# Scratch destination of the squared-sum pass in the layer norms on the Scalar engine, with the final norm given its own buffer

A Trainium2 kernel in raw Bass, reviewed for correctness before it was run.

## The reference

~~~python
import math
import jax, jax.numpy as jnp
from jax import lax
import numpy as np
D_MODEL = 1024
BATCH = 1
SEQ = 256
DEPTH = 2
D_MIX = D_MODEL
D_GROUP = D_MIX // 4
HEAD_DIM = 64
RET_HEADS = D_GROUP // HEAD_DIM
ML_HEADS = D_GROUP // HEAD_DIM
CHUNK = 128
S5_CH = 16
S5_GROUPS = D_GROUP // S5_CH
S5_STATE = 64
HY_ORDER = 2
HY_EMB = 33
HY_BANDS = (HY_EMB - 1) // 2
HY_FFN = 64
HY_FAST_DECAY = 0.3
HY_SLOW_DECAY = 1.5
HY_TARGET = 1e-2
SHORT_CONV = 3
D_FF = 2816
N_EXPERTS = 8
TOP_K = 2
D_FF_EXPERT = 3584
ROPE_BASE = 10000.0
EPS = 1e-5
DN_ALPHA = (2 * DEPTH) ** 0.25
DN_BETA = (8 * DEPTH) ** -0.25
N_DENSE = (DEPTH + 1) // 2
N_MOE = DEPTH // 2
RET_COLS = 4 * D_GROUP
S5_COLS = D_GROUP
HY_COLS = (HY_ORDER + 1) * D_GROUP
ML_COLS = 4 * D_GROUP + 4 * ML_HEADS
D_IN = RET_COLS + S5_COLS + HY_COLS + ML_COLS
kernel_name = "hybrid_parallel_heads_encoder"
def layer_norm(x, w, b):
    xf = x.astype(jnp.float32)
    mu = jnp.mean(xf, -1, keepdims=True)
    var = jnp.mean(jnp.square(xf - mu), -1, keepdims=True)
    y = (xf - mu) * lax.rsqrt(var + EPS) * w.astype(jnp.float32) + b.astype(jnp.float32)
    return y.astype(x.dtype)
def head_norm(h, w):
    mu = jnp.mean(h, -1, keepdims=True)
    var = jnp.mean(jnp.square(h - mu), -1, keepdims=True)
    y = (h - mu) * lax.rsqrt(var + EPS)
    return y.reshape(h.shape[0], h.shape[1], -1) * w.astype(jnp.float32)
def flip(t):
    return t[:, ::-1]
def short_conv(x, w, b):
    L = x.shape[1]
    pad = SHORT_CONV // 2
    xp = jnp.pad(x, ((0, 0), (pad, pad), (0, 0)))
    y = b
    for j in range(SHORT_CONV):
        y = y + xp[:, j:j + L] * w[j]
    return y
def rotary(t):
    L = t.shape[1]
    half = HEAD_DIM // 2
    inv = ROPE_BASE ** (-jnp.arange(half, dtype=jnp.float32) / half)
    ang = jnp.arange(L, dtype=jnp.float32)[:, None] * inv[None, :]
    cos = jnp.cos(ang)[None, :, None, :]
    sin = jnp.sin(ang)[None, :, None, :]
    t1, t2 = t[..., :half], t[..., half:]
    return jnp.concatenate([t1 * cos - t2 * sin, t2 * cos + t1 * sin], -1)
def to_chunks(t):
    B_, L = t.shape[:2]
    t = t.reshape(B_, L // CHUNK, CHUNK, *t.shape[2:])
    return jnp.moveaxis(t, (1, 3), (0, 2))
def from_chunks(t):
    t = jnp.moveaxis(t, (0, 2), (1, 3))
    return t.reshape(t.shape[0], -1, *t.shape[3:])
def retention_scan(q, k, v, log_gamma, include_diag):
    B_, L, H, d = q.shape
    pos = jnp.arange(CHUNK, dtype=jnp.float32)
    lag = pos[:, None] - pos[None, :]
    mask = lag >= 0 if include_diag else lag > 0
    d_in = jnp.where(mask[None], jnp.exp(log_gamma[:, None, None] * jnp.maximum(lag, 0.0)[None]), 0.0)
    q_dec = jnp.exp(log_gamma[:, None] * (pos[None, :] + 1.0))[None, :, :, None]
    k_dec = jnp.exp(log_gamma[:, None] * (CHUNK - 1.0 - pos[None, :]))[None, :, :, None]
    c_dec = jnp.exp(log_gamma * CHUNK)[None, :, None, None]
    def step(state, blk):
        qi, ki, vi = blk
        s = jnp.einsum("bhnd,bhmd->bhnm", qi, ki) * d_in
        out = jnp.einsum("bhnm,bhme->bhne", s, vi) + jnp.einsum("bhnd,bhde->bhne", qi, state) * q_dec
        state = state * c_dec + jnp.einsum("bhmd,bhme->bhde", ki * k_dec, vi)
        return state, out
    state0 = jnp.zeros((B_, H, d, d), jnp.float32)
    _, out = lax.scan(step, state0, (to_chunks(q), to_chunks(k), to_chunks(v)))
    return from_chunks(out)
def retention_mixer(p, gn_w):
    B_, L, _ = p.shape
    q, k, v, g = jnp.split(p.astype(jnp.float32), 4, axis=-1)
    shp = (B_, L, RET_HEADS, HEAD_DIM)
    q = rotary(q.reshape(shp))
    k = rotary(k.reshape(shp)) * HEAD_DIM ** -0.5
    v = v.reshape(shp)
    log_gamma = jnp.log(1.0 - 2.0 ** (-5.0 - jnp.arange(RET_HEADS, dtype=jnp.float32)))
    o = retention_scan(q, k, v, log_gamma, True) + flip(retention_scan(flip(q), flip(k), flip(v), log_gamma, False))
    return jax.nn.silu(g) * head_norm(o, gn_w)
def s5_mixer(u, a_re, a_im, log_dt, b_re, b_im, c_re, c_im, d_skip, w_glu):
    B_, L, _ = u.shape
    f32 = jnp.float32
    uf = u.astype(f32)
    ug = uf.reshape(B_, L, S5_GROUPS, S5_CH)
    a = lax.complex(a_re.astype(f32), a_im.astype(f32))
    delta = jnp.exp(log_dt.astype(f32))[..., None]
    a_bar = jnp.exp(a * delta)
    b = lax.complex(b_re.astype(f32), b_im.astype(f32))
    b_bar = ((a_bar - 1.0) / a)[..., None] * b[None]
    c = lax.complex(c_re.astype(f32), c_im.astype(f32))
    def combine(e1, e2):
        a1, x1 = e1
        a2, x2 = e2
        return a1 * a2, a2 * x1 + x2
    def run(direction, reverse):
        bu = jnp.einsum("gpc,blgc->blgp", b_bar[direction], ug)
        decay = jnp.broadcast_to(a_bar[direction], bu.shape)
        _, states = lax.associative_scan(combine, (decay, bu), reverse=reverse, axis=1)
        return jnp.einsum("gcp,blgp->blgc", c[direction], states).real
    y = (run(0, False) + run(1, True)).reshape(B_, L, D_GROUP) + d_skip.astype(f32) * uf
    z = jax.nn.gelu(y)
    return z * jax.nn.sigmoid(z @ w_glu.astype(f32))
def hyena_filters(L, w1, b1, w2, b2, w3, freq):
    f32 = jnp.float32
    t = jnp.linspace(0.0, 1.0, L, dtype=f32)[:, None]
    w = 2.0 * math.pi * jnp.arange(L, dtype=f32)[:, None] / L
    bands = jnp.linspace(1e-4, HY_BANDS - 1, HY_BANDS, dtype=f32)[None, :]
    z = jnp.concatenate([t, jnp.cos(bands * w), -jnp.sin(bands * w)], axis=-1)
    fr = freq.astype(f32)
    h = jnp.sin(fr * (z @ w1.astype(f32) + b1.astype(f32)))
    h = jnp.sin(fr * (h @ w2.astype(f32) + b2.astype(f32)))
    h = (h @ w3.astype(f32)).reshape(L, HY_ORDER, 2, D_GROUP)
    max_decay = math.log(HY_TARGET) / HY_FAST_DECAY
    min_decay = math.log(HY_TARGET) / HY_SLOW_DECAY
    rates = jnp.abs(jnp.linspace(min_decay, max_decay, D_GROUP, dtype=f32))
    h = h * jnp.exp(-t * rates)[:, None, None, :]
    return h * lax.rsqrt(jnp.sum(jnp.square(h), axis=(0, 2), keepdims=True))
def fft_long_conv(u, h_fwd, h_bwd):
    L = u.shape[1]
    kern = jnp.concatenate([h_fwd, jnp.zeros_like(h_fwd[:1]), h_bwd[:0:-1]], axis=0)
    kf = jnp.fft.rfft(kern, n=2 * L, axis=0)
    uf = jnp.fft.rfft(u, n=2 * L, axis=1)
    return jnp.fft.irfft(uf * kf[None], n=2 * L, axis=1)[:, :L]
def hyena_mixer(p, conv_w, conv_b, w1, b1, w2, b2, w3, freq, bias):
    L = p.shape[1]
    f32 = jnp.float32
    pc = short_conv(p.astype(f32), conv_w.astype(f32), conv_b.astype(f32))
    parts = jnp.split(pc, HY_ORDER + 1, axis=-1)
    filt = hyena_filters(L, w1, b1, w2, b2, w3, freq)
    bias = bias.astype(f32)
    z = parts[0]
    for n in range(HY_ORDER):
        z = parts[n + 1] * (fft_long_conv(z, filt[:, n, 0], filt[:, n, 1]) + z * bias[n])
    return z
def mlstm_scan(q, k, v, log_i, log_f):
    B_, L, H, d = q.shape
    causal = jnp.tril(jnp.ones((CHUNK, CHUNK), bool))
    def step(carry, blk):
        c_mem, n_mem, m_prev = carry
        qi, ki, vi, ii, fi = blk
        a = jnp.cumsum(fi, axis=-1)
        a_end = a[..., -1]
        dmat = jnp.where(causal, a[..., :, None] - a[..., None, :] + ii[..., None, :], -jnp.inf)
        inter = a + m_prev[..., None]
        m_row = jnp.maximum(inter, jnp.max(dmat, -1))
        s = jnp.einsum("bhnd,bhmd->bhnm", qi, ki) * jnp.exp(dmat - m_row[..., None])
        w_inter = jnp.exp(inter - m_row)
        num = jnp.einsum("bhnm,bhme->bhne", s, vi) + w_inter[..., None] * jnp.einsum("bhnd,bhde->bhne", qi, c_mem)
        den = jnp.sum(s, -1) + w_inter * jnp.einsum("bhnd,bhd->bhn", qi, n_mem)
        h = num / jnp.maximum(jnp.abs(den), jnp.exp(-m_row))[..., None]
        g = a_end[..., None] - a + ii
        m_new = jnp.maximum(a_end + m_prev, jnp.max(g, -1))
        wk = jnp.exp(g - m_new[..., None])[..., None] * ki
        carry_decay = jnp.exp(a_end + m_prev - m_new)
        c_mem = carry_decay[..., None, None] * c_mem + jnp.einsum("bhmd,bhme->bhde", wk, vi)
        n_mem = carry_decay[..., None] * n_mem + jnp.sum(wk, axis=2)
        return (c_mem, n_mem, m_new), h
    carry0 = (jnp.zeros((B_, H, d, d), jnp.float32), jnp.zeros((B_, H, d), jnp.float32), jnp.zeros((B_, H), jnp.float32))
    _, h = lax.scan(step, carry0, (to_chunks(q), to_chunks(k), to_chunks(v), to_chunks(log_i), to_chunks(log_f)))
    return from_chunks(h)
def mlstm_mixer(p, conv_w, conv_b, gate_b, gn_w):
    B_, L, _ = p.shape
    f32 = jnp.float32
    pf = p.astype(f32)
    qk, v, o, gates = jnp.split(pf, [2 * D_GROUP, 3 * D_GROUP, 4 * D_GROUP], axis=-1)
    qk = jax.nn.silu(short_conv(qk, conv_w.astype(f32), conv_b.astype(f32)))
    q, k = jnp.split(qk, 2, axis=-1)
    shp = (B_, L, ML_HEADS, HEAD_DIM)
    q = q.reshape(shp)
    k = k.reshape(shp) * HEAD_DIM ** -0.5
    v = v.reshape(shp)
    gates = gates.reshape(B_, L, 4, ML_HEADS) + gate_b.astype(f32)
    i_fw, f_fw, i_bw, f_bw = gates[:, :, 0], gates[:, :, 1], gates[:, :, 2], gates[:, :, 3]
    h_fw = mlstm_scan(q, k, v, i_fw, jax.nn.log_sigmoid(f_fw))
    h_bw = flip(mlstm_scan(flip(q), flip(k), flip(v), flip(i_bw), flip(jax.nn.log_sigmoid(f_bw))))
    return jax.nn.sigmoid(o) * head_norm(h_fw + h_bw, gn_w)
def token_mixer(h, w_in, w_out, ret_gn_w,
                s5_a_re, s5_a_im, s5_log_dt, s5_b_re, s5_b_im, s5_c_re, s5_c_im, s5_d, s5_w_glu,
                hy_conv_w, hy_conv_b, hy_w1, hy_b1, hy_w2, hy_b2, hy_w3, hy_freq, hy_bias,
                ml_conv_w, ml_conv_b, ml_gate_b, ml_gn_w):
    proj = h @ w_in
    p_ret, p_s5, p_hy, p_ml = jnp.split(proj, [RET_COLS, RET_COLS + S5_COLS, RET_COLS + S5_COLS + HY_COLS], axis=-1)
    y = jnp.concatenate([
        retention_mixer(p_ret, ret_gn_w),
        s5_mixer(p_s5, s5_a_re, s5_a_im, s5_log_dt, s5_b_re, s5_b_im, s5_c_re, s5_c_im, s5_d, s5_w_glu),
        hyena_mixer(p_hy, hy_conv_w, hy_conv_b, hy_w1, hy_b1, hy_w2, hy_b2, hy_w3, hy_freq, hy_bias),
        mlstm_mixer(p_ml, ml_conv_w, ml_conv_b, ml_gate_b, ml_gn_w),
    ], axis=-1)
    return y.astype(h.dtype) @ w_out
def swiglu(x, w1, w3, w2):
    return (jax.nn.silu(x @ w1) * (x @ w3)) @ w2
def moe_swiglu(x, router, w1, w3, w2):
    B_, L, D = x.shape
    xt = x.reshape(B_ * L, D)
    logits = (xt @ router).astype(jnp.float32)
    top_val, top_idx = lax.top_k(logits, TOP_K)
    gate = jax.nn.softmax(top_val, axis=-1)
    combine = jnp.einsum("tk,tke->te", gate, jax.nn.one_hot(top_idx, N_EXPERTS, dtype=jnp.float32))
    out = jnp.zeros_like(xt)
    for e in range(N_EXPERTS):
        out = out + combine[:, e:e + 1].astype(x.dtype) * swiglu(xt, w1[e], w3[e], w2[e])
    return out.reshape(B_, L, D)
def setup_inputs(seed: int = 0) -> dict:
    key = jax.random.key(seed)
    ks = iter(jax.random.split(key, 64))
    f32 = jnp.float32
    def nrm(shape, scale):
        return jax.random.normal(next(ks), shape, f32) * scale
    def gain(shape):
        return 1.0 + nrm(shape, 0.02)
    G, P = S5_GROUPS, S5_STATE
    ig = nrm((DEPTH, 2, ML_HEADS), 0.1)
    fg = jnp.linspace(3.0, 6.0, ML_HEADS, dtype=f32) + nrm((DEPTH, 2, ML_HEADS), 0.01)
    return {
        "x": nrm((BATCH, SEQ, D_MODEL), 1.0),
        "ln_in_w": gain((D_MODEL,)),
        "ln_in_b": nrm((D_MODEL,), 0.02),
        "w_in": nrm((DEPTH, D_MODEL, D_IN), D_MODEL ** -0.5),
        "w_out": nrm((DEPTH, D_MIX, D_MODEL), DN_BETA * D_MIX ** -0.5),
        "ret_gn_w": gain((DEPTH, D_GROUP)),
        "s5_a_re": -0.5 + nrm((DEPTH, 2, G, P), 0.01),
        "s5_a_im": math.pi * jnp.arange(P, dtype=f32) + nrm((DEPTH, 2, G, P), 0.01),
        "s5_log_dt": jax.random.uniform(next(ks), (DEPTH, 2, G), f32, math.log(1e-3), math.log(1e-1)),
        "s5_b_re": nrm((DEPTH, G, P, S5_CH), (2 * S5_CH) ** -0.5),
        "s5_b_im": nrm((DEPTH, G, P, S5_CH), (2 * S5_CH) ** -0.5),
        "s5_c_re": nrm((DEPTH, 2, G, S5_CH, P), (2 * P) ** -0.5),
        "s5_c_im": nrm((DEPTH, 2, G, S5_CH, P), (2 * P) ** -0.5),
        "s5_d": nrm((DEPTH, D_GROUP), 1.0),
        "s5_w_glu": nrm((DEPTH, D_GROUP, D_GROUP), D_GROUP ** -0.5),
        "hy_conv_w": nrm((DEPTH, SHORT_CONV, HY_COLS), SHORT_CONV ** -0.5),
        "hy_conv_b": nrm((DEPTH, HY_COLS), 0.02),
        "hy_w1": nrm((DEPTH, HY_EMB, HY_FFN), HY_EMB ** -0.5),
        "hy_b1": nrm((DEPTH, HY_FFN), 0.1),
        "hy_w2": nrm((DEPTH, HY_FFN, HY_FFN), HY_FFN ** -0.5),
        "hy_b2": nrm((DEPTH, HY_FFN), 0.1),
        "hy_w3": nrm((DEPTH, HY_FFN, HY_ORDER * 2 * D_GROUP), HY_FFN ** -0.5),
        "hy_freq": 1.0 + nrm((DEPTH, HY_FFN), 0.01),
        "hy_bias": nrm((DEPTH, HY_ORDER, D_GROUP), 1.0),
        "ml_conv_w": nrm((DEPTH, SHORT_CONV, 2 * D_GROUP), SHORT_CONV ** -0.5),
        "ml_conv_b": nrm((DEPTH, 2 * D_GROUP), 0.02),
        "ml_gate_b": jnp.stack([ig[:, 0], fg[:, 0], ig[:, 1], fg[:, 1]], axis=1),
        "ml_gn_w": gain((DEPTH, D_GROUP)),
        "ln1_w": gain((DEPTH, D_MODEL)),
        "ln1_b": nrm((DEPTH, D_MODEL), 0.02),
        "ln2_w": gain((DEPTH, D_MODEL)),
        "ln2_b": nrm((DEPTH, D_MODEL), 0.02),
        "ffn_w1": nrm((N_DENSE, D_MODEL, D_FF), D_MODEL ** -0.5),
        "ffn_w3": nrm((N_DENSE, D_MODEL, D_FF), D_MODEL ** -0.5),
        "ffn_w2": nrm((N_DENSE, D_FF, D_MODEL), DN_BETA * D_FF ** -0.5),
        "moe_router": nrm((N_MOE, D_MODEL, N_EXPERTS), D_MODEL ** -0.5),
        "moe_w1": nrm((N_MOE, N_EXPERTS, D_MODEL, D_FF_EXPERT), D_MODEL ** -0.5),
        "moe_w3": nrm((N_MOE, N_EXPERTS, D_MODEL, D_FF_EXPERT), D_MODEL ** -0.5),
        "moe_w2": nrm((N_MOE, N_EXPERTS, D_FF_EXPERT, D_MODEL), DN_BETA * D_FF_EXPERT ** -0.5),
    }
def reference(x, ln_in_w, ln_in_b, w_in, w_out, ret_gn_w,
              s5_a_re, s5_a_im, s5_log_dt, s5_b_re, s5_b_im, s5_c_re, s5_c_im, s5_d, s5_w_glu,
              hy_conv_w, hy_conv_b, hy_w1, hy_b1, hy_w2, hy_b2, hy_w3, hy_freq, hy_bias,
              ml_conv_w, ml_conv_b, ml_gate_b, ml_gn_w,
              ln1_w, ln1_b, ln2_w, ln2_b,
              ffn_w1, ffn_w3, ffn_w2, moe_router, moe_w1, moe_w3, moe_w2):
    h = layer_norm(x, ln_in_w, ln_in_b)
    for l in range(DEPTH):
        mix = token_mixer(h, w_in[l], w_out[l], ret_gn_w[l],
                          s5_a_re[l], s5_a_im[l], s5_log_dt[l], s5_b_re[l], s5_b_im[l],
                          s5_c_re[l], s5_c_im[l], s5_d[l], s5_w_glu[l],
                          hy_conv_w[l], hy_conv_b[l], hy_w1[l], hy_b1[l], hy_w2[l], hy_b2[l],
                          hy_w3[l], hy_freq[l], hy_bias[l],
                          ml_conv_w[l], ml_conv_b[l], ml_gate_b[l], ml_gn_w[l])
        h = layer_norm(DN_ALPHA * h + mix, ln1_w[l], ln1_b[l])
        if l % 2 == 0:
            f = swiglu(h, ffn_w1[l // 2], ffn_w3[l // 2], ffn_w2[l // 2])
        else:
            f = moe_swiglu(h, moe_router[l // 2], moe_w1[l // 2], moe_w3[l // 2], moe_w2[l // 2])
        h = layer_norm(DN_ALPHA * h + f, ln2_w[l], ln2_b[l])
    return h
_drawn_inputs = setup_inputs
def setup_inputs(seed=0):
    import zlib
    import numpy as np
    out = dict(_drawn_inputs(seed))
    spreads = {}
    factors = {'ret_gn_w': 8.0,
     's5_a_re': 64.0,
     's5_a_im': 54.408,
     's5_log_dt': 63.888,
     's5_b_re': 51.544,
     's5_b_im': 64.0,
     's5_c_re': 57.12,
     's5_c_im': 64.0,
     'hy_freq': 5.627,
     'ml_conv_b': 7.51,
     'ml_gn_w': 16.956,
     'hy_conv_b': 2.879}
    for name, (base, spread) in spreads.items():
        noise = np.random.default_rng([zlib.crc32(name.encode()), seed]).standard_normal(out[name].shape)
        drawn = base * np.exp(spread * noise) if base else spread * noise
        out[name] = __import__('jax').numpy.asarray(drawn.astype(out[name].dtype))
    for name, factor in factors.items():
        out[name] = (out[name] * factor).astype(out[name].dtype)
    return out
~~~

## The kernel before

This version failed with a data race:

~~~text
RaceCondition: Single-core race (core 0)
WRITE(sc) without proper synchronization with prior op READ(place1_86) which is PE instruction #6768, but this WRITE is only synchronized with PE instructions through #6766.
Prior Instruction I-8942 :  PE Matmult out=[dt.float32@bank5_set:[[512, 128], [1, 512]]] in=[dt.float32r@y_lo_80_set+512:[[1024, 128], [1, 512]], dt.float32r@place1_86_set+128:[[256, 128], [1, 128]]] start_tensor_calc=False stop_tensor_calc=True tile_size=(128, 128) tile_position=(0, 0)  update:S[ex_scatter_psum]++1
Current Instruction I-15979 : ACT Activation wait:S[ln_minus_mean]>=5 out=[dt.float32@sc_set+1024:[[2048, 128], [1, 1024]], dt.float32@small_set+359:[[368, 128], [1, 1]]] in=[dt.float32@ret_set:[[2048, 128], [1, 1024]], dt.float32@small_set+357:[[368, 128], [1, 1]], 1, 0] func=ActivationFunctionType.Square  update:S[ln_squares_summed]++1
~~~

Parts that the change does not touch are left out, as marked.

~~~python
import math
from contextlib import ExitStack
import numpy as np
import concourse.bass as bass
from concourse import mybir
F32 = mybir.dt.float32
F32R = mybir.dt.float32r
I32 = mybir.dt.int32
ALU = mybir.AluOpType
ACT = mybir.ActivationFunctionType
AX = mybir.AxisListType
P = 128
D = 1024
L = 256
TT = L // P
KT = D // P
DEPTH = 2
DG = 256
HD = 64
H = DG // HD
N_STATE = 64
S5_CH = 16
D_FF = 2816
D_FFE = 3584
NE = 8
EPS = 1e-5
ALPHA = (2 * DEPTH) ** 0.25
FC = 256
NC_FF = D_FF // FC
NC_E = D_FFE // FC
SLOTS = 4
SLOT = 3 * KT * FC
MIX = KT * 512
CH = NE * NC_E
HS = KT // 2
UPW = 2 * KT * FC
SPLIT = ((0, 0), (1, 0), (0, 1))
SPLIT_SLOT = 1
FF_SLOTS = (2, 3, 0)
MOE_SLOTS = (2, 3, 0, 1)
UNITS = (0, 8, 9, 10, 11, 1, 2, 3, 6, 7, 4, 5)
POS = {u: p for p, u in enumerate(UNITS)}
UNIT_BANK = (5, 6, 5, 6, 5, 6, 5, 6, 5, 6, 1, 2)
VW = H * (HD + 1)
VO = VW + DG
WIN_LOADS = ((0, (0, 3)), (1, (8, 9)), (2, (10, 11)), (1, (1, 2)), (2, (6, 7)), (0, (4, 5)))
WOUT_LOADS = ((1, 2), (2, 7))
OUT_ORDER = (3, 2, 0, 1)
TILES = ((0, 1), (1, 0), (0, 1), (1, 0), (0, 1))
HT_BANK = (0, 4, 0, 0)
LINE = 64
MAGIC = 12582912.0
TURN = 6.2831850
INV2PI = 1.0 / (2.0 * math.pi)
NEG = -1.0e30
# ... lines 56 to 61 left out
CONST, CONST_W = columns([
# ... lines 63 to 66 left out
PAR, PAR_W = columns([
# ... lines 68 to 70 left out
def trunk(nc, x, ln, const, par, w_in, w_out, ffn, moe, tab, out):
    ctx = ExitStack()
    with ctx:
        place_of = {}
        def sb(name, shape, dt=F32):
            tensor = ctx.enter_context(nc.sbuf_tensor(name, shape, dt))
# ... lines 77 to 79 left out
        def sem(name):
            return ctx.enter_context(nc.semaphore(name))
# ... lines 82 to 89 left out
        pr = sb("pr", [P, PAR_W])
        hT = sb("hT", [P, KT, L])
        ret = sb("ret", [P, 2048])
        vo = sb("vo", [P, -(-TT * VO // LINE) * LINE])
# ... lines 94 to 96 left out
        spec = sb("spec", [P, 2, TT, 512])
        sc = sb("sc", [P, 2048])
        small = sb("small", [P, 368])
        over = sb("over", [P, 8], I32)
        def over_sb(name, under, first, shape):
            return nc.alloc_sbuf_tensor_at(name, shape, F32R, offset=place_of[under] + 4 * first)
        xs = f"ring{SPLIT_SLOT}"
        ff_x = [over_sb("ff_x_hi", "hT", 0, [P, KT, L]), over_sb("ff_x_lo", xs, 0, [P, KT, L])]
        ff_up = [over_sb(f"ff_up_{n}", xs, (1 + i) * KT * L, [P, 2, KT, P]) for i, n in enumerate(("hi", "lo"))]
        ff_up_first = [over_sb(f"ff_up_first_{n}", "ring0", i * KT * L, [P, 2, KT, P]) for i, n in enumerate(("hi", "lo"))]
        ff_w2 = [over_sb(f"ff_w2_{n}", "lnb", i * D, [P, D]) for i, n in enumerate(("hi", "lo"))]
        ff_w2_end = [over_sb(f"ff_w2_end_{n}", "yT", i * D, [P, D]) for i, n in enumerate(("hi", "lo"))]
        ff_mid = [over_sb(f"ff_mid_{n}", "sc", 1024 + i * 512, [P, 2, L]) for i, n in enumerate(("hi", "lo"))]
        ex_w2_hi = [over_sb(f"ex_w2_hi{i}", a, 0, [P, 2 * D]) for i, a in enumerate(("spec", "hT"))]
        ex_mid = [over_sb("ex_mid_hi", "cv", 2048, [P, 2, L]), over_sb("ex_mid_lo", "uT", 0, [P, 2, L])]
        assert UPW <= CONST["rot_c"][0] and 2 * KT * P <= PAR["gate_w"][0]
# ... lines 113 to 123 left out
        h_lo = over_sb("h_lo", "h", 0, [P, TT, D])
        pick_x = over_sb("pick_x", "sc", 1024, [P, TT, 2 * P])
        place = [over_sb(f"place{i}", "sc", 1536 + i * 256, [P, L]) for i in range(2)]
        bank = [ctx.enter_context(nc.psum_tensor(f"bank{i}", [P, 512], F32)) for i in range(8)]
        def K(name, rows=P):
# ... lines 129 to 150 left out
        sqr = lnf[:, 512:1024]
        ytm = [a.rearrange("p (t c) -> p t c", t=TT) for a in (sc[:, 0:512], lnf[:, 1024:1536])]
        st = sc[:, 512:1536].rearrange("p (b m n) -> p b m n", b=2, m=2)
        ztm = sc[:, 0:512].rearrange("p (t c) -> p t c", t=TT)
        cvf = cv[:, :, :].rearrange("p t n -> p (t n)")
        yTf = yT[:, :, :].rearrange("p k n -> p (k n)")
# ... lines 157 to 165 left out
        wmask = cvf[:, 0:1024].rearrange("p (q d b n) -> p q d b n", q=2, d=2, b=2)
        wml = sc[:, 256:1792].rearrange("p (q b n) -> p q b n", q=2, b=6)
        def s5_table(i):
            src = ring[3][:, i * 1024:(i + 1) * 1024] if i < 6 else ring[2][:, (i - 2) * 1024:(i - 1) * 1024]
            return src.rearrange("p (s d n) -> p s d n", s=2, d=2)
        s5_work = [ring[2][:, q * 1024:(q + 1) * 1024].rearrange("p (s d n) -> p s d n", s=2, d=2) for q in range(4)]
        s5z = ring[2][:, 512:1024].rearrange("p (t n) -> p t n", t=2)
        s5s = ring[2][:, 1024:1536].rearrange("p (t n) -> p t n", t=2)
        tst = yTf.rearrange("p (b s m) -> p b s m", b=2, s=2)
        spec_half = [spec[:, s].rearrange("p t n -> p (t n)") for s in range(2)]
        work = [sc[:, :], cvf]
        filt_ = [a.rearrange("p (t o d c) -> p t o d c", t=TT, o=2, d=2) for a in (yTf, ret[:, :])]
        fsq_ = [[a.rearrange("p (o d c) -> p o d c", o=2, d=2) for a in b]
# ... lines 179 to 201 left out
        sums = sm(353, 4).rearrange("p (t c) -> p t c", t=2)
        nmean, squares = sm(357, 2), sm(359, 2)
        rt = [vo[:, 16 * i:16 * i + 16].rearrange("p (t e) -> p t e", t=2) for i in range(8)]
        posx = vo[:, 128:160].rearrange("p (t e) -> p t e", t=2)
# ... lines 206 to 208 left out
        rt1 = vo[:, 448:456]
        sil = [sc[:, i * 256:(i + 1) * 256] for i in range(2)]
        mid = sc[:, 512:768]
        alpha_id = sc[:, 768:768 + P]
        acc = ret[:, :].rearrange("p (t d) -> p t d", t=2)
        o = spec[:, :, :, :].rearrange("p s t n -> p s (t n)")
        LAST = ((0, 0), (1, 0), (0, 1), (1, 1))
        LAST_BANK = (6, 7, 4, 5)
# ... lines 217 to 298 left out
        SPEC_BANK = (5, 6, 4, 7)
        NLN = 5
        block = ctx.enter_context(nc.Block())
        @block.sync
        def _(sp):
# ... lines 304 to 308 left out
            def load_win(l, j):
                b, _ = win_use(l, j)
                if j >= 3:
                    before = WIN_LOADS[{3: 1, 4: 2, 5: 0}[j]] if j < 6 else WIN_LOADS[j - 3]
                    sp.wait_ge(pj, 12 * l + POS[before[1][1]] + 1)
                src = w_in[l, j] if j < 6 else w_out[l, j - 6]
                sp.dma_start(win[b][:, :], src).then_inc(win_in[b], 16)
            def load_up(c, chunk):
                s = MOE_SLOTS[c % SLOTS]
# ... lines 318 to 417 left out
        def _(po):
            nc.gpsimd.memset(mhalf, -0.5).then_inc(init, 1)
            po.wait_ge(init, 1)
            for n in range(NLN):
                if n in (1, 3):
# ... lines 423 to 428 left out
                    for i in range(8):
                        po.wait_ge(b_x, 2 * (8 * l + i + 1))
                        T = s5_table(i)
# ... lines 432 to 441 left out
        def _(pe):
# ... lines 443 to 446 left out
            def logits(i):
                t = TILES[3][i]
                rw = W("router").rearrange("p (k n) -> p k n", k=KT)
                for k in range(KT):
                    if k % HS == 0:
                        pe.wait_ge(ht_ready, 12 + 2 * i + k // HS + 1)
                    ins = mm(bank[6][:, t * NE:(t + 1) * NE], hT[:, k, t * P:(t + 1) * P], rw[:, k, :],
                             start=(k == 0), stop=(k == KT - 1))
                ins.then_inc(q_lg, 1)
# ... lines 456 to 514 left out
            def unit(l, i):
# ... lines 516 to 528 left out
                if i < 6:
                    for q in range(2):
                        c = (2 * part + q) * P
                        for k in range(KT):
                            ins = mm(b[:, q * L:(q + 1) * L], w[:, k, c:c + P], hT[:, k, :],
                                     start=(k == 0), stop=(k == KT - 1))
                else:
# ... lines 536 to 541 left out
                    for k in range(KT):
                        x = hT[:, k, part * P:(part + 1) * P]
                        if with_gates:
                            mm(bank[4][:, part * 16:(part + 1) * 16], x, gw[:, k, :], start=(k == 0), stop=(k == KT - 1))
                        ins = mm(b[:, :], x, w[:, k, :], start=(k == 0), stop=(k == KT - 1))
                ins.then_inc(pj, 1)
            def hyena_transposes(l, n):
# ... lines 549 to 553 left out
                for t in range(TT):
                    for c in range(2):
                        src = cv[:, c, t * P:(t + 1) * P]
                        ins = tr(bank[0][:, t * DG + c * P:t * DG + (c + 1) * P], src, ident)
                ins.then_inc(z_tr, 1)
            def hyena_forward(l, n):
# ... lines 560 to 695 left out
            GROUPS = {"ret": (0, 1), "s5": (2, 3), "hyena": (4, 5), "mlstm": (6, 7)}
            done = {}
            def out_product(l, group, b):
                if group in ("ret", "mlstm"):
# ... lines 700 to 704 left out
                t, hf = b // 2, b % 2
                n = done.setdefault((l, b), 0)
                done[(l, b)] = n + 1
                s, v = win_use(l, 6 + hf)
                if n == 0:
# ... lines 710 to 720 left out
                if n == 3:
                    assert b == OUT_ORDER[sum(done[key] == 4 for key in done if key[0] == l) - 1]
                    ins.then_inc(mix_ready, 1)
            def mix_0():
# ... lines 725 to 897 left out
            def dense():
                NU = 2 * NC_FF
# ... lines 900 to 1013 left out
                for f in range(2):
                    ins = tr(bank[4 + g % 2][:, f * P:(f + 1) * P], mid[:, f * P:(f + 1) * P], ident)
                ins.then_inc(e_mt, 1)
            def down(g):
                x, c = g // NC_E, g % NC_E
                last = g % CH == CH - 1
                if last:
                    pe.wait_ge(e_ll, g // CH + 1)
                else:
                    pe.wait_ge(e_wl, g + 1)
                pe.wait_ge(e_mid, g + 1)
                lo = ring_lo[MOE_SLOTS[g % SLOTS]]
                for hf in range(2):
                    for f in range(2):
                        if last and f and hf == 0:
                            pe.wait_ge(e_wl, g + 1)
                        i = f * D + hf * 512
                        w2 = (ex_w2_hi[g % 2][:, i:i + 512], lo[:, UPW + i:UPW + i + 512])
                        for m, (a, b) in enumerate(SPLIT):
                            ins = mm(bank[2 * (x % 2) + hf][:, :], ex_mid[a][:, g % 2, f * P:(f + 1) * P], w2[b],
                                     start=(c == 0 and f == 0 and m == 0),
                                     stop=(c == NC_E - 1 and f == 1 and m == 2))
                    if last and hf == 0:
                        ins.then_inc(e_dh, 1)
                    if g % CH == CH - 2 and hf == 0:
                        mid_transposes(g + 1)
                ins.then_inc(e_dn, 1)
            pe.sem_inc(e_dn, 2)
            def all_experts(b):
                x0 = b * NE
                pe.wait_ge(q_lo, TT)
                for q in range(2):
                    gather(x0 // 2, q)
                for i in range(CH):
                    g = b * CH + i
                    x, c = g // NC_E, g % NC_E
                    up(g, i > 0)
                    if i:
                        down(g - 1)
                    else:
                        placing(x0)
                    if x > x0 and c in (3, 5):
                        scatter(x - 1, c - 3)
                    if x % 2 == 0:
                        if c == 7:
                            placing(x + 1)
                    elif x < x0 + NE - 1:
                        if c == 7:
                            pe.wait_ge(e_acc, 4 * x)
                        if 7 <= c < 11:
                            gather((x + 1) // 2, c - 7)
                        if c == 11:
                            placing(x + 1)
                down(b * CH + CH - 1)
                scatter_last(x0 + NE - 1)
            all_experts(0)
            pe.wait_ge(q_px, 2)
            crowded = pe.value_load(over[0:1, 0:1], min_val=0, max_val=1)
            with pe.If(crowded == 1):
                all_experts(1)
        @block.scalar
        def _(ac):
            act = nc.scalar.activation
            def keep_h_hi(t):
                act(h_hi[t][:, :], h[:, t, :], ACT.Copy).then_inc(q_hi, 1)
            def sum_squares(src, t, done):
                ac.wait_ge(ln_mean, done)
                act(sc[:, 1024:2048], src[:, t, :], ACT.Square, bias=nmean[:, t:t + 1],
                    accum_out=squares[:, t:t + 1]).then_inc(ln_sq, 1)
            def evacuate_h(n):
                dst = ff_x[0] if n == 1 else hT
                for i, t in enumerate(TILES[n]):
                    if n == 3 and i:
                        keep_h_hi(TILES[3][0])
                    for j in range(2):
                        ac.wait_ge(ht_ps, 4 * n + 2 * i + j + 1)
                        act(dst[:, 4 * j:4 * j + 4, t * P:(t + 1) * P],
                            bank[HT_BANK[n] + 2 * t + j][:, :].rearrange("p (q n) -> p q n", q=4), ACT.Copy
                            ).then_inc(ht_ready, 1)
            def s5_step(l):
                ac.wait_ge(s_par, 16 * (l + 1))
                act(s5v[0], W("log_dt"), ACT.Exp).then_inc(c_dt, 1)
            def s5_radius(l):
                ac.wait_ge(c_th, l + 1)
                act(s5v[4], s5v[1], ACT.Exp).then_inc(c_exp, 1)
            def pre(l, k):
                fx, fsq, filt, rnorm = fx_[l], fsq_[l], filt_[l], rnorm_[l]
                if k in (0, 1):
                    ac.wait_ge(f_red, 2 * l + k + 1)
                    act(fx[3], fx[2], ACT.Sin).then_inc(f_sin, 1)
                elif k in (3, 5):
                    t = (k - 3) // 2
                    ac.wait_ge(f_win, 4 * l + 2 * t + 2)
                    act(fsq[t], filt[:, t], ACT.Square).then_inc(f_sq, 1)
                elif k == 6:
                    ac.wait_ge(f_sum, l + 1)
                    act(rnorm, pre_bank[l][0][:, :], ACT.Sqrt).then_inc(f_sqrt, 1)
                elif k == 11:
                    act(s5v[5], s5v[3], ACT.Abs).then_inc(ach, 1)
                    act(s5v[6], s5v[3], ACT.Sin, scale=TURN).then_inc(c_exp, 1)
                    ac.wait_ge(ach, l + 1)
                    ac.wait_ge(s_pos, 16)
                    act(s5v[7], s5v[5], ACT.Sin, scale=-TURN, bias=K("halfpi")).then_inc(c_exp, 1)
                elif 13 <= k < 21:
                    i = k - 13
                    v = 8 * l + i
                    tfr = tfr_[l][i % 2]
                    ac.wait_ge(t_ph, v + 1)
                    if l == 0:
                        b = s5_table(i).rearrange("p s d n -> p s (d n)")
                    else:
                        b = tst[:, i % 2]
                        if i >= 2:
                            ac.wait_ge(t_st[i % 2], 16 * (i // 2))
                    act(b[:, 1], tfr, ACT.Sin, scale=TURN).then_inc(t_tab, 1)
                    act(b[:, 0], tfr, ACT.Abs).then_inc(t_tab, 1)
                    ac.wait_ge(t_tab, 3 * v + 2)
                    act(b[:, 0], b[:, 0], ACT.Sin, scale=-TURN, bias=K("halfpi")).then_inc(t_tab, 1)
                    if l:
                        ac.wait_ge(t_tab, 3 * v + 3)
                        ac.dma_start(tab[l, i].rearrange("p (s n) -> p s n", s=2), b).then_inc(t_st[i % 2], 16)
            def take_unit(l, i):
                b = bank[UNIT_BANK[POS[i]]]
                ac.wait_ge(pj, 12 * l + POS[i] + 1)
                if i == 0:
                    act(uT[:, :, :], b[:, :].rearrange("p (t n) -> p t n", t=2), ACT.Copy).then_inc(u_ev, 1)
                elif i < 6:
                    for q in range(2):
                        t = 2 * (i - 1) + q
                        act(cv[:, t, :], b[:, q * L:(q + 1) * L], ACT.Identity,
                            scale=conv_w[:, t, 1:2], bias=conv_w[:, t, 3:4]).then_inc(cv_c, 1)
                elif i < 10:
                    t = i - 8
# ... lines 1147 to 1156 left out
            def hyena(l, n):
                u = 2 * l + n
                ac.wait_ge(z_tr, u + 1)
                act(sc[:, 0:512], bank[0][:, :], ACT.Copy).then_inc(z_tm, 1)
            def head_out(m, b, gn, k0):
                ac.wait_ge(n_tr, m + 1)
# ... lines 1163 to 1176 left out
            def ml_log(l):
                ac.wait_ge(m_abs, l + 1)
                act(ex, ex, ACT.Exp, scale=-1.0).then_inc(m_exp, 1)
                ac.wait_ge(m_exp, l + 1)
                act(ex, ex, ACT.Ln, bias=1.0).then_inc(m_ln, 1)
            def ml_floor(l):
                ac.wait_ge(m_cols, l + 1)
                act(emm, colsb[:, 16:32], ACT.Exp).then_inc(m_em, 1)
            def ml_exps(l, a):
# ... lines 1186 to 1189 left out
                for d in range(2):
                    m, n = (0, 1) if d == 0 else (1, 0)
                    col = (d * 2 + m) * H + a
                    act(w[:, 3 * d + 2], c[:, d * L + n * P:d * L + (n + 1) * P], ACT.Exp, scale=-1.0,
                        bias=colsb[:, col:col + 1]).then_inc(m_w, 1)
                    for t in range(TT):
                        col = (d * 2 + t) * H + a
                        act(w[:, 3 * d + t], wmask[:, a % 2, d, t, :], ACT.Exp,
                            bias=colsb[:, col:col + 1]).then_inc(m_w, 1)
            def s5_gelu(l):
                ac.wait_ge(b_v, l + 1)
# ... lines 1201 to 1239 left out
                take_unit(0, 5)
                silu_qk(0, 5)
                head_out(0, 4, W("ret_gn"), 0)
                s5_gate(0)
                ml_exps(0, 0)
                ml_exps(0, 1)
                ml_exps(0, 2)
                ml_exps(0, 3)
                ac.wait_ge(pj, 12)
                for w in range(2):
                    ff_up_hi(0, w)
                head_out(1, 4, W("ml_gn"), 6)
            def mix_1():
                take_unit(1, 0)
                take_unit(1, 8)
                take_unit(1, 9)
                take_unit(1, 10)
                take_unit(1, 11)
                take_unit(1, 1)
                take_unit(1, 2)
                take_unit(1, 3)
                ml_gates(1, 0)
                hyena(1, 0)
                ml_gates(1, 1)
                ml_log(1)
                hyena(1, 1)
                ml_floor(1)
                ret_qk(1)
                take_unit(1, 4)
                silu_qk(1, 4)
                take_unit(1, 5)
                silu_qk(1, 5)
                s5_gelu(1)
                s5_gate(1)
                head_out(2, 4, W("ret_gn"), 0)
                ml_exps(1, 0)
                ml_exps(1, 1)
                ml_exps(1, 2)
                ml_exps(1, 3)
                ac.wait_ge(z_out, 4)
                ac.wait_ge(r_st, 8)
                ac.wait_ge(up_in[MOE_SLOTS[0]], 16)
                for q in range(2):
                    split_up(q, MOE_SLOTS[0])
                head_out(3, 4, W("ml_gn"), 6)
            def split_up(q, s):
                wt = ring[s][:, 0:UPW].rearrange("p (k n) -> p k n", k=KT)
                act(ex_up_hi[:, HS * q:HS * (q + 1), :], wt[:, HS * q:HS * (q + 1), :], ACT.Copy).then_inc(e_uh, 1)
            def ff_up_hi(u, w):
                s, v = ff_use(u // 2)
                if w == 0 and u % 2 == 0:
                    ac.wait_ge(loaded[s], v)
                wt = ring[s][:, 0:2 * KT * FC].rearrange("p (k w n) -> p k w n", k=KT, w=2)
                act((ff_up if u else ff_up_first)[0][:, w], wt[:, :, w, (u % 2) * P:(u % 2 + 1) * P], ACT.Copy
                    ).then_inc(d_uh, 1)
            def ff_w2_hi(u, dst):
                w2 = ring[ff_use(u // 2)[0]][:, 2 * KT * FC + (u % 2) * D:][:, 0:D]
                act(dst[0][:, :], w2, ACT.Copy).then_inc(d_wh, 1)
            evacuate_h(0)
            for l in range(DEPTH):
                if l == 0:
                    mix_0()
                else:
                    mix_1()
                a, b = TILES[2 * l + 1]
                sum_squares(h, a, 2 * l + 1)
                if l == 0:
                    act(alpha_id, ident, ACT.Copy, scale=ALPHA).then_inc(d_id, 1)
                sum_squares(h, b, 2 * l + 2)
                evacuate_h(2 * l + 1)
                if l == 0:
                    for u in range(2 * NC_FF):
                        if u < 2 * NC_FF - 1:
                            ac.wait_ge(d_up, 2 * u + 1)
                            ff_up_hi(u + 1, 0)
                        if u == 1:
                            s5_step(1)
                        if PRE1.get(u) == 11:
                            pre(1, 11)
                        elif PRE1.get(u - 1, 11) != 11:
                            pre(1, PRE1[u - 1])
                        ac.wait_ge(d_up, 2 * u + 2)
                        act(sil[u % 2], bank[4 + u % 2][:, 0:L], ACT.Silu).then_inc(d_sil, 1)
                        if u < 2 * NC_FF - 1:
                            ff_up_hi(u + 1, 1)
                        ac.wait_ge(d_pr, u + 1)
                        act(ff_mid[0][:, u % 2, :], mid, ACT.Copy).then_inc(d_mh, 1)
                        if u:
                            ac.wait_ge(d_dn, u)
                        if u < 2 * NC_FF - 1:
                            ff_w2_hi(u, ff_w2)
                        if u == 2 * NC_FF - 2:
                            for q in range(2):
                                ac.wait_ge(t_st[q], 16 * 4)
                            ff_w2_hi(u + 1, ff_w2_end)
                        if u == 1:
                            s5_radius(1)
                    evacuate_h(2)
            keep_h_hi(TILES[3][1])
            for t in TILES[3]:
                act(acc[:, t, :], h[:, t, :], ACT.Copy, scale=ALPHA).then_inc(q_res, 1)
            ac.wait_ge(q_l, 1)
            act(rt[2], rt[2], ACT.Exp).then_inc(q_ex, 1)
            def take_x(m, q):
                ac.wait_ge(e_g, 4 * m + (q + 1))
                for i in range(2):
                    ins = act(ex_x[(2 * m + i) % 3][0][:, 2 * q:2 * q + 2, :],
                              bank[6 + q % 2][:, :].rearrange("p (k e s) -> p k e s", k=2, e=2)[:, :, i, :], ACT.Copy)
                ins.then_inc(e_xh, 1)
            def take_y(x):
                for q in range(2):
                    if x % NE == NE - 1 and q == 0:
                        ac.wait_ge(e_dh, x // NE + 1)
                    else:
                        ac.wait_ge(e_dn, x * NC_E + NC_E + 2)
                    act(y_hi[:, q * 512:(q + 1) * 512], bank[2 * (x % 2) + q][:, :], ACT.Copy).then_inc(e_y, 1)
            def mid_hi(g):
                ac.wait_ge(e_mt, g + 1)
                act(ex_mid[0][:, g % 2, :], bank[4 + g % 2][:, 0:L], ACT.Copy).then_inc(e_mh, 1)
            def all_experts(b):
                x0 = b * NE
                if b:
                    ac.wait_ge(o_ready, 3)
                    ac.wait_ge(up_in[MOE_SLOTS[CH % SLOTS]], 16 * (CH // SLOTS + 1))
                    ac.wait_ge(e_uu, 2 * CH)
                    for q in range(2):
                        split_up(q, MOE_SLOTS[CH % SLOTS])
                for q in range(4):
                    take_x(x0 // 2, q)
                for i in range(CH):
                    g = b * CH + i
                    x, c = g // NC_E, g % NC_E
                    here, after = (MOE_SLOTS[(g + k) % SLOTS] for k in range(2))
                    more = i < CH - 1
                    if i:
                        mid_hi(g - 1)
                    if 8 <= c < 12 and x % 2 and x < x0 + NE - 1:
                        take_x((x + 1) // 2, c - 8)
                    if more:
                        ac.wait_ge(up_in[after], 16 * ((g + 1) // SLOTS + 1))
                        ac.wait_ge(e_uu, 2 * g + 1)
                        split_up(0, after)
                    if not more:
                        ac.wait_ge(w2_in[here], 16 * (g // SLOTS + 1))
                        ac.wait_ge(e_dn, g + 1)
                        for f, done_ in enumerate((e_lh, e_wh)):
                            act(ex_w2_hi[g % 2][:, f * D:(f + 1) * D], ring[here][:, UPW + f * D:UPW + (f + 1) * D],
                                ACT.Copy).then_inc(done_, 1)
                    ac.wait_ge(e_uu, 2 * g + 2)
                    act(sil[g % 2], bank[4 + g % 2][:, 0:L], ACT.Silu).then_inc(e_sil, 1)
                    if not more:
                        continue
                    split_up(1, after)
                    ac.wait_ge(w2_in[here], 16 * (g // SLOTS + 1))
                    ac.wait_ge(e_dn, g + 1)
                    act(ex_w2_hi[g % 2][:, :], ring[here][:, UPW:SLOT], ACT.Copy).then_inc(e_wh, 1)
                    if c == 1 and x > x0:
                        take_y(x - 1)
                mid_hi(b * CH + CH - 1)
                take_y(x0 + NE - 1)
                for t in range(TT):
                    sum_squares(acc, t, 2 * DEPTH + 2 * b + t + 1)
            all_experts(0)
            ac.wait_ge(q_px, 2)
            crowded = ac.value_load(over[0:1, 0:1], min_val=0, max_val=1)
            with ac.If(crowded == 1):
                all_experts(1)
                ac.wait_ge(ln_var, 2 * NLN + 2)
                act(rstd, var, ACT.Sqrt).then_inc(o_sd, 1)
        @block.vector
        def _(ve):
            tt, ts, stt = nc.vector.tensor_tensor, nc.vector.tensor_scalar, nc.vector.scalar_tensor_tensor
            count = [0]
            def link(ins):
                count[0] += 1
                ins.then_inc(dch, 1)
                ve.wait_ge(dch, count[0])
            def layer_norm(n, src, ready):
                def stats(i, t):
                    ready(i)
                    for c in range(2):
                        ins = nc.vector.bn_stats(bst[:, t, c, :], src(t, c))
                    link(ins)
                    link(nc.vector.bn_aggr(mv[:, t, :], bst[:, t].rearrange("p c s -> p (c s)")))
                    ts(var[:, t:t + 1], mv[:, t, 1:2], EPS, None, ALU.add).then_inc(ln_var, 1)
                for i, t in enumerate(TILES[n]):
                    if n or i == 0:
                        stats(i, t)
                    if n == 0 and i == 0:
                        stats(1, TILES[0][1])
                    if i == 0:
                        ve.wait_ge(s_ln, 16 * (n + 1))
                    for c in range(2):
                        part = slice(c * 512, (c + 1) * 512)
                        ins = stt(out=h[:, t, part], in0=src(t, c), scalar=mv[:, t, 0:1], in1=ln_home(n)[:, part],
                                  op0=ALU.subtract, op1=ALU.mult)
                    link(ins)
                    ve.wait_ge(ln_rstd, 2 * n + i + 1)
                    stt(out=h[:, t, :], in0=h[:, t, :], scalar=rstd[:, t:t + 1], in1=ln_home(n)[:, D:2 * D],
                        op0=ALU.mult, op1=ALU.add).then_inc(h_ready, 1)
            def minus_mean(t):
                ts(nmean[:, t:t + 1], sums[:, t, 0:1], sums[:, t, 1:2], -1.0 / D, ALU.add, ALU.mult).then_inc(ln_mean, 1)
            def variance(t, done):
                ve.wait_ge(ln_sq, done)
                ts(var[:, t:t + 1], squares[:, t:t + 1], 1.0 / D, EPS, ALU.mult, ALU.add).then_inc(ln_var, 1)
            def mixed_norm(l):
                n = 2 * l + 1
                a, b = TILES[n]
                cen_ = ret.rearrange("p (t d) -> p t d", t=TT)
                def residual(q):
                    ve.wait_ge(mix_ready, 4 * l + q + 1)
                    t, c = OUT_ORDER[q] // 2, OUT_ORDER[q] % 2
                    part = h[:, t, c * 512:(c + 1) * 512]
                    link(stt(out=part, in0=part, scalar=ALPHA, in1=bank[2 * t + c][:, :], op0=ALU.mult, op1=ALU.add,
                             accum_out=sums[:, t, c:c + 1]))
                def centre(i, t):
                    ve.wait_ge(ln_mean, 2 * l + i + 1)
                    link(stt(out=cen_[:, t, :], in0=h[:, t, :], scalar=nmean[:, t:t + 1], in1=lnb[:, 0:D],
                             op0=ALU.add, op1=ALU.mult))
                def scale(i, t):
                    ve.wait_ge(ln_rstd, 2 * n + i + 1)
                    stt(out=h[:, t, :], in0=cen_[:, t, :], scalar=rstd[:, t:t + 1], in1=lnb[:, D:2 * D],
                        op0=ALU.mult, op1=ALU.add).then_inc(h_ready, 1)
                residual(0)
                residual(1)
                minus_mean(a)
                ve.wait_ge(s_ln, 16 * (n + 1))
# ... lines 1467 to 1698 left out
            def ml_norm(l):
# ... lines 1700 to 1706 left out
                link(nc.vector.reciprocal(rden, den))
                hs = [sc[:, q * 512:(q + 1) * 512].rearrange("p (g c) -> p g c", g=8) for q in range(2)]
                for d in range(2):
                    for t in range(TT):
# ... lines 1711 to 1717 left out
            def s5_tile_products(l, i):
                v = 8 * l + i
                T = s5_table(i)
# ... lines 1721 to 1730 left out
            def s5_tile_scan(l, i):
# ... lines 1732 to 1734 left out
                T = s5_table(i)
# ... lines 1736 to 1903 left out
            layer_norm(0, of(h), lambda i: ve.wait_ge(s_x[TILES[0][i]], 16))
            for l in range(DEPTH):
                ve.wait_ge(ht_ready, 8 * l + 4)
                if l == 0:
# ... lines 1908 to 1990 left out
            def add(x, q0):
                for q in (q0, q0 + 1):
                    ve.wait_ge(e_sc, x * 4 + (q + 1))
                    part = acc[:, q // 2, (q % 2) * 512:(q % 2 + 1) * 512]
                    stt(out=part, in0=bank[6 + q % 2][:, :], scalar=comb[:, q // 2, x % NE:x % NE + 1], in1=part,
                        op0=ALU.mult, op1=ALU.add).then_inc(e_acc, 1)
# ... lines 1997 to 2027 left out
            def add_last(x, n):
                t, hf = LAST[n]
                ve.wait_ge(e_sc, x * 4 + n + 1)
                part = acc[:, t, hf * 512:(hf + 1) * 512]
                stt(out=part, in0=bank[LAST_BANK[n]][:, :], scalar=comb[:, t, x % NE:x % NE + 1], in1=part,
                    op0=ALU.mult, op1=ALU.add, accum_out=sums[:, t, hf:hf + 1]).then_inc(e_acc, 1)
            def last_norm(b):
                x = b * NE + NE - 1
                def centre(t):
                    ve.wait_ge(ln_mean, 2 * DEPTH + 2 * b + t + 1)
                    link(stt(out=o[:, t, :], in0=acc[:, t, :], scalar=nmean[:, t:t + 1], in1=lnb[:, 0:D],
                             op0=ALU.add, op1=ALU.mult))
                def scale(t, a, z):
# ... lines 2041 to 2051 left out
                centre(0)
                variance(0, 2 * DEPTH + 2 * b + 1)
                if b:
                    variance(1, 2 * DEPTH + 2 * b + 2)
                    ve.wait_ge(o_sd, 1)
                    link(nc.vector.reciprocal(rstd, rstd))
                    scale(0, 0, D)
                    centre(1)
                else:
                    centre(1)
                    ve.wait_ge(ln_rstd, 2 * NLN - 1)
                    scale(0, 0, D)
                    variance(1, 2 * DEPTH + 2)
                    ve.wait_ge(ln_rstd, 2 * NLN)
                scale(1, 0, 512)
# ... lines 2067 to 2121 left out
def constants():
# ... lines 2123 to 2144 left out
    put("iota", np.tile(p, (P, 1)))
# ... lines 2146 to 2150 left out
    put("pos", np.tile(np.stack([f, L - 1 - f]).reshape(1, -1), (P, 1)))
# ... lines 2152 to 2158 left out
    put("lower", np.tile((e[None, :] < e[:, None]).reshape(1, -1), (P, 1)))
    return c.astype(np.float32)
def parameters(a):
    out = np.zeros((DEPTH, P, PAR_W), np.float32)
    for l in range(DEPTH):
        o = out[l]
        def put(name, v, rows=P):
# ... lines 2166 to 2205 left out
def kernel(**inputs):
# ... lines 2207 to 2211 left out
    w_in = np.stack([np.stack([
        a["w_in"][l][:, np.concatenate([cols[u] for u in w[1] if u in cols])].reshape(KT, P, 512)
        .transpose(1, 0, 2).reshape(P, MIX) for w in WIN_LOADS]) for l in range(DEPTH)])
    w_out = np.stack([a["w_out"][l].reshape(KT, P, 2, 512).transpose(2, 1, 0, 3).reshape(2, P, KT * 512)
                      for l in range(DEPTH)])
    moe = np.empty((NE * NC_E, P, SLOT), np.float32)
    for e in range(NE):
        moe[e * NC_E:(e + 1) * NC_E] = chunks(a["moe_w1"][0, e], a["moe_w3"][0, e], a["moe_w2"][0, e])
    norms = [("ln_in_w", "ln_in_b", None)] + [(f"ln{k}_w", f"ln{k}_b", l) for l in range(DEPTH) for k in (1, 2)]
    rows = [np.concatenate([a[w] if l is None else a[w][l], a[b] if l is None else a[b][l]]) for w, b, l in norms]
    ln = np.broadcast_to(np.stack(rows)[:, None, :], (len(rows), P, 2 * D)).copy()
# ... lines 2223 to 2226 left out
    args = [nc.dram_tensor(n, list(v.shape), F32, kind="ExternalInput").ap() for n, v in arrays.items()]
    tab = nc.dram_tensor("tab", [DEPTH, 8, P, 4 * L], F32, kind="Internal").ap()
    out = nc.dram_tensor("out", [L, D], F32, kind="ExternalOutput").ap()
# ... lines 2230 to 2233 left out
~~~

## The change

The layer norms after the mixers and after the experts obtain their variance from a Scalar-engine `Square` pass, of which only `accum_out` matters; the elementwise result is discarded. `sum_squares` now takes the discard buffer as an argument. The mixer norms keep `sc[:, 1024:2048]`. The final norm discards into the first half of `hT`, whose last expert weights have been consumed by then, so the pass can start while the last scatter still reads its placement matrices in `sc`.

~~~diff
--- before.py
+++ after.py
@@ -1075,11 +1075,11 @@
         def _(ac):
             act = nc.scalar.activation
             def keep_h_hi(t):
                 act(h_hi[t][:, :], h[:, t, :], ACT.Copy).then_inc(q_hi, 1)
-            def sum_squares(src, t, done):
+            def sum_squares(src, t, done, to):
                 ac.wait_ge(ln_mean, done)
-                act(sc[:, 1024:2048], src[:, t, :], ACT.Square, bias=nmean[:, t:t + 1],
+                act(to, src[:, t, :], ACT.Square, bias=nmean[:, t:t + 1],
                     accum_out=squares[:, t:t + 1]).then_inc(ln_sq, 1)
             def evacuate_h(n):
                 dst = ff_x[0] if n == 1 else hT
                 for i, t in enumerate(TILES[n]):
@@ -1301,12 +1301,12 @@
                     mix_0()
                 else:
                     mix_1()
                 a, b = TILES[2 * l + 1]
-                sum_squares(h, a, 2 * l + 1)
+                sum_squares(h, a, 2 * l + 1, sc[:, 1024:2048])
                 if l == 0:
                     act(alpha_id, ident, ACT.Copy, scale=ALPHA).then_inc(d_id, 1)
-                sum_squares(h, b, 2 * l + 2)
+                sum_squares(h, b, 2 * l + 2, sc[:, 1024:2048])
                 evacuate_h(2 * l + 1)
                 if l == 0:
                     for u in range(2 * NC_FF):
                         if u < 2 * NC_FF - 1:
@@ -1397,9 +1397,9 @@
                         take_y(x - 1)
                 mid_hi(b * CH + CH - 1)
                 take_y(x0 + NE - 1)
                 for t in range(TT):
-                    sum_squares(acc, t, 2 * DEPTH + 2 * b + t + 1)
+                    sum_squares(acc, t, 2 * DEPTH + 2 * b + t + 1, hT[:, 0:D // L, :])
             all_experts(0)
             ac.wait_ge(q_px, 2)
             crowded = ac.value_load(over[0:1, 0:1], min_val=0, max_val=1)
             with ac.If(crowded == 1):
~~~

## The check

The check is the build for the chip, then a run in the instruction-level simulator with its race detector on. The run must end, and the outputs must be finite and agree with the reference within bounds. The ways it can end:

A. it passes
B. a data race: two accesses to the same memory (SBUF, PSUM or DRAM) that nothing orders, a PSUM bank conflict among them
C. a semaphore race: a wait that different increments can meet, or an increment or clear that is not ordered with a wait and can change what the wait sees
D. deadlock or hang: instructions wait on each other for ever, whether the build finds the cycle, the simulator stops, or the run times out
E. NaN or inf turns up in an output or on the way
F. wrong values: finite, but they differ from the reference by more than the check allows
G. a read of memory that was never written or still holds another tile's data, or an access out of bounds
H. the build refuses the kernel: no space, an operand or instruction that the hardware rules do not allow, or a check of the builder such as low-precision accumulation
I. the chip stops the program with an error

## The review, before the run

**Old conflict.** `place[1]` lies at `sc` 1792:2048. The last scatter matmul reads it, while `ln_mean >= 5` does not prove that all of token tile 1 was added. The final `act` no longer names `sc`, so that pair of accesses is gone.

**New buffer, most at risk.** `hT` is [128, 8, 256], or 2048 words per partition. `hT[:, 0:D // L, :]` is its first 1024 words.

In the expert phase the same bytes are `ex_w2_hi[1]` (`over_sb(..., a, 0, [P, 2 * D])` with `a = "hT"`), used by odd `g`. The last chunk is `g = CH - 1 = 8*14 - 1 = 111`, which is odd. So the final `down` reads exactly this buffer, and the ordering must be shown.

- **PE reads.** `pe.sem_inc(e_dn, 2)` plus one increment per `down` gives 114 after `down(111)`. Before the squares, ACT runs `take_y(7)`. Its `q == 1` trip waits `e_dn >= 7*14 + 14 + 2 = 114`. That increment sits on the final matmul of `down(111)`, and `down(111)` is the last `down` that reads `ex_w2_hi[1]`. The Trainium skill page "TensorE: Matmul & The Clock Gate" says matmuls complete in program order, so every earlier read is covered. Later scatters read `y_*` and `place*`, not `hT`.
- **Reads that form the low parts of w2.** The producer is not shown. PE waits on `e_ll` and `e_wl >= g + 1` inside the last `down`, so those reads reach ACT through `e_dn`.
- **Older `hT` users.** The logits and `ff_x_hi` come before ACT's own `ex_w2_hi[1]` writes, which already had to be ordered behind them.
- **Hidden overlays.** Some `over_sb` lines are not shown. A tensor live in `hT` at this point would already collide with `ex_w2_hi[1]`, which fills all of `hT` on every odd chunk.

**Crowded second pass.** For `x = 15` the wait is 15*14 + 16 = 226, which equals 224 downs plus 2. ACT rewrites `ex_w2_hi[1]` itself at `g = 113`, behind its own wait `o_ready >= 3`, whose third increment VectorE makes only after its waits on `ln_sq` for the first pass's squares, and PE reads it only after the `e_wl`/`e_ll` chain. Nothing reads the discarded squares.

**Two squares into one scratch.** Both trips of `for t in range(TT)` write the same 1024 words from ACT. The mixer norms do the same with `sc`, and the earlier run passed those before reaching instruction 15979.

**Semaphores.** No wait or increment changed. `ln_mean` thresholds stay at 5 and 6 (7 and 8 in the second pass). `ln_sq` still gets one increment per call, against `variance(0, 5)` and `variance(1, 6)`.

**Source and accumulator.** `acc` is `ret` and `squares` is in `small`; neither overlaps `hT`. `add_last` for tile 1 writes the other half of `acc` while tile 0 is squared.

**Output buffer.** `o` is `spec`, the even-chunk weight buffer, last read by `down(110)`. VectorE reaches the norm through `e_sc` increments issued after that point, so `centre` is safe.

**Shape and type.** The destination is [128, 4, 256] against a source of [128, 1024]. Both hold 1024 contiguous words per partition, so the streamed order is the same. Other visible calls rearrange one side so the shapes agree. A strict shape check in the builder would refuse this one, and no visible line rules that out. `accum_out` is [128, 1] and sums the whole free extent. `hT` is float32, as is the source.

**Numerics and initialisation.** The discarded values are never read, the sum is unchanged, and `hT` is fully written before reuse.

**Least trusted place.** The unmatched destination shape in `hT[:, 0:D // L, :]` deserves the least trust. Next is the norm tail after this instruction, which the failed run never completed and which is only partly visible.

A 0.69, B 0.10, C 0.02, D 0.02, E 0.01, F 0.03, G 0.01, H 0.11, I 0.01.

Forecast: A.

## The result

The version failed with a data race.

~~~text
RaceCondition: Single-core race (core 0)
WRITE(hT) without proper synchronization with prior op WRITE(hT) which is Activation instruction #942, but this WRITE is only synchronized with Activation instructions through #941.
Prior Instruction I-15979 : ACT Activation wait:S[ln_minus_mean]>=5 out=[dt.float32@hT_set:[[2048, 128], [1, 1024]], dt.float32@small_set+359:[[368, 128], [1, 1]]] in=[dt.float32@ret_set:[[2048, 128], [1, 1024]], dt.float32@small_set+357:[[368, 128], [1, 1]], 1, 0] func=ActivationFunctionType.Square  update:S[ln_squares_summed]++1
Current Instruction I-15981 : ACT Activation wait:S[ln_minus_mean]>=6 out=[dt.float32@hT_set:[[2048, 128], [1, 1024]], dt.float32@small_set+360:[[368, 128], [1, 1]]] in=[dt.float32@ret_set+1024:[[2048, 128], [1, 1024]], dt.float32@small_set+358:[[368, 128], [1, 1]], 1, 0] func=ActivationFunctionType.Square  update:S[ln_squares_summed]++1
~~~

## The repair

A later version passed the same check. Against the failing version:

~~~diff
--- before.py
+++ after.py
@@ -1392,19 +1392,19 @@
                     split_up(1, after)
                     ac.wait_ge(w2_in[here], 16 * (g // SLOTS + 1))
                     ac.wait_ge(e_dn, g + 1)
                     act(ex_w2_hi[g % 2][:, :], ring[here][:, UPW:SLOT], ACT.Copy).then_inc(e_wh, 1)
                     if c == 1 and x > x0:
                         take_y(x - 1)
                 mid_hi(b * CH + CH - 1)
                 take_y(x0 + NE - 1)
                 for t in range(TT):
-                    sum_squares(acc, t, 2 * DEPTH + 2 * b + t + 1, hT[:, 0:D // L, :])
+                    sum_squares(acc, t, 2 * DEPTH + 2 * b + t + 1, hT[:, t * HS:(t + 1) * HS, :])
             all_experts(0)
             ac.wait_ge(q_px, 2)
             crowded = ac.value_load(over[0:1, 0:1], min_val=0, max_val=1)
             with ac.If(crowded == 1):
                 all_experts(1)
                 ac.wait_ge(ln_var, 2 * NLN + 2)
                 act(rstd, var, ACT.Sqrt).then_inc(o_sd, 1)
         @block.vector
         def _(ve):
~~~

## Why

**The fault.** The loop `for t in range(TT)` calls `sum_squares(acc, t, 2 * DEPTH + 2 * b + t + 1, hT[:, 0:D // L, :])` twice. The destination does not depend on `t`. Both `Square` activations therefore write words 0 to 1023 of `hT`, since `D // L` is 4 and 4 * 256 = 1024. The message prints `hT_set:[[2048, 128], [1, 1024]]` for both instructions.

With `b = 0` the waits are `ln_mean >= 5` for `t = 0` and `ln_mean >= 6` for `t = 1`. These are the waits printed on I-15979 and I-15981. The second write may start only after the first has finished if its wait carries that fact, and it does not.

**Why the wait carries nothing.** `ln_mean` is incremented by `minus_mean` on the Vector engine. In the lines shown, that engine learns that a square is done only through `ve.wait_ge(ln_sq, done)` in `variance`. In `last_norm`, on the `b = 0` path, the calls run `centre(0)`, then `variance(0, 2 * DEPTH + 2 * b + 1)`, then `centre(1)`.

`centre(1)` itself waits for `ln_mean >= 6`. No `minus_mean` call stands between `centre(0)` and `centre(1)`, and nothing is left out there. The sixth increment must therefore come before `centre(0)`, and so before the wait for `ln_sq >= 5`. Through that wait it cannot depend on the first square, and the message shows that no other path orders the two.

This agrees with "only synchronized with Activation instructions through #941". I-15979 is #942. By code order, the activation before it is the last copy of `take_y(x0 + NE - 1)`. That copy plausibly reaches the second wait through the last scatter, `add_last` and `minus_mean`; the scatter's own waits are left out.

**What was there before.** The previous version sent both final squares to `sc[:, 1024:2048]`, so it had the same overlap. Its run stopped at I-15979 on the older conflict with `place1_86`. The change cured that conflict, and the run went on to the next instruction pair.

**The repair.** `hT[:, t * HS:(t + 1) * HS, :]` with `HS = KT // 2 = 4` gives words 0 to 1023 for `t = 0` and words 1024 to 2047 for `t = 1`. The two writes share no byte, so no order between them is needed. This is a real removal of the overlap. No visible line reads the discarded squares, and the useful sums already had separate columns (`small` +359 and +360). The diff contains only this one line.

The upper half of `hT` is also part of `ex_w2_hi[1]`. `take_y`'s wait on `e_dn` covers its last matmul readers for both halves, and the repaired version passed.

**Not settled.** The mixer norms still send both squares to one `sc` range and are not flagged. The rest of `mixed_norm` after its wait on `s_ln` is left out, so the edge that orders them cannot be shown. Whether the runs took the `crowded` second pass is not shown either.

## On a chip

As far as the code shows, only the checker objects: the overlapping bytes are discarded squares that no visible line reads, and the two sums go to different columns. The skill pages call ScalarE's queue strict FIFO, but none of them measures two unsynchronised ScalarE writes to the same bytes.

## The review in hindsight

The review found the right pair of writes and then dismissed it: "Both trips of `for t in range(TT)` write the same 1024 words from ACT. The mixer norms do the same with `sc`, and the earlier run passed those before reaching instruction 15979." It assumed without checking that what ordered the mixer pair also ordered the final pair. An order carried by `ln_mean` has to come from the Vector engine's sequence, which is a different function here (`last_norm`, not `mixed_norm`).

The visible part of `last_norm` settles it. `centre(1)` needs `ln_mean >= 6`, and no `minus_mean` call lies between `centre(0)` and `centre(1)`. The increment therefore precedes the only visible wait on the first square, the one in `variance(0, ...)`. Under "Semaphores" the review counted the thresholds of `ln_mean` and `ln_sq` but did not ask which increment follows which wait.

The place it trusted least, the shape of `hT[:, 0:D // L, :]`, was no obstacle: the tool prints it built as `[1, 1024]`. Its ordering of the PE reads before the first square held, since the run accepted that write. It also rightly noted that the failed run had never completed the tail after I-15979.

## What to carry to other kernels

When a scratch destination is moved, check it against itself over the trips of its loop as well as against its old and new neighbours. Here the checker counted two ScalarE writes to the same bytes as a race because no wait before the second depended on the completion of the first, even though no visible line reads the bytes. A similar pair elsewhere that passes proves nothing until the increments and waits of the other engine are placed in order for this pair. A run stopped by one race says nothing about the instructions after it.
